# A change to a kernel

A Trainium2 kernel in raw Bass. Each change is traced through the code before it is run; then its result is given, and at the end why.

## The inputs

From the reference program:

~~~python
D_MODEL = 1024
BATCH = 1
SEQ = 512
DEPTH = 2
GRID_W = 64
CTX_LEN = 256
HEAD_DIM = 64
NA_HEADS = 4
NA_WIN_R = 8
NA_WIN_C = 16
NA_QCB = 16
NA_BAND = 32
FNET_GROUPS = 4
FNET_GROUP_DIM = 64
SWA_HEADS = 4
SWA_KV_HEADS = 2
SWA_WINDOW = 128
SWA_BLOCK = 128
HGRN_HEADS = 4
HGRN_DK = 64
HGRN_DV = 64
HGRN_CHUNK = 64
ROPE_THETA = 10000.0
EPS = 1e-6
W_A = NA_HEADS * HEAD_DIM
W_B = FNET_GROUPS * FNET_GROUP_DIM
W_C = SWA_HEADS * HEAD_DIM
W_C_KV = SWA_KV_HEADS * HEAD_DIM
W_DK = HGRN_HEADS * HGRN_DK
W_DV = HGRN_HEADS * HGRN_DV
D_MIX = W_A + W_B + W_C + W_DV
IN_SPLITS = (W_A, W_A, W_A, W_B, W_C, W_C_KV, W_C_KV, W_DK, W_DK, W_DK, W_DV, W_DV)
D_IN = sum(IN_SPLITS)
D_FF = -(-8 * D_MODEL // (3 * 256)) * 256
kernel_name = "hybrid_natten_fnet_swa_hgrn2_dit"
F32 = jnp.float32
_drawn_inputs = setup_inputs
def setup_inputs(seed: int = 0) -> dict:
    key = jax.random.key(seed)
    ks = jax.random.split(key, 20)
    nrm = lambda k, shape, s: jax.random.normal(k, shape, F32) * s
    return {
        'x': nrm(ks[0], (BATCH, SEQ, D_MODEL), 1.0),
        'c': nrm(ks[1], (BATCH, D_MODEL), 1.0),
        'ctx': nrm(ks[2], (BATCH, CTX_LEN, D_MODEL), 1.0),
        'c_ctx': nrm(ks[3], (D_MODEL,), 1.0),
        'w_ada': nrm(ks[4], (DEPTH, D_MODEL, 6 * D_MODEL), 0.5 * D_MODEL ** -0.5),
        'b_ada': nrm(ks[5], (DEPTH, 6 * D_MODEL), 0.02),
        'g_pre_mix': 1.0 + nrm(ks[6], (DEPTH, D_MODEL), 0.1),
        'g_post_mix': 1.0 + nrm(ks[7], (DEPTH, D_MODEL), 0.1),
        'g_pre_ffn': 1.0 + nrm(ks[8], (DEPTH, D_MODEL), 0.1),
        'g_post_ffn': 1.0 + nrm(ks[9], (DEPTH, D_MODEL), 0.1),
        'w_in': nrm(ks[10], (DEPTH, D_MODEL, D_IN), D_MODEL ** -0.5),
        'w_out': nrm(ks[11], (DEPTH, D_MIX, D_MODEL), D_MIX ** -0.5),
        'na_rpb': nrm(ks[12], (DEPTH, NA_HEADS, 2 * NA_WIN_R - 1, 2 * NA_WIN_C - 1), 0.2),
        'w_fnet': nrm(ks[13], (DEPTH, W_B, W_B), W_B ** -0.5),
        'swa_sink': nrm(ks[14], (DEPTH, SWA_HEADS), 1.0),
        'hgrn_lb_logits': nrm(ks[15], (2, DEPTH, W_DK), 1.0),
        'hgrn_norm_g': 1.0 + nrm(ks[16], (DEPTH, W_DV), 0.1),
        'w_ffn_in': nrm(ks[17], (DEPTH, D_MODEL, 2 * D_FF), D_MODEL ** -0.5),
        'w_ffn_out': nrm(ks[18], (DEPTH, D_FF, D_MODEL), D_FF ** -0.5),
    }
def setup_inputs(seed=0):
    import zlib
    import numpy as np
    out = dict(_drawn_inputs(seed))
    spreads = {}
    factors = {'na_rpb': 8.0, 'swa_sink': 8.0, 'hgrn_lb_logits': 3.341}
    for name, (base, spread) in spreads.items():
        noise = np.random.default_rng([zlib.crc32(name.encode()), seed]).standard_normal(out[name].shape)
        drawn = base * np.exp(spread * noise) if base else spread * noise
        out[name] = __import__('jax').numpy.asarray(drawn.astype(out[name].dtype))
    for name, factor in factors.items():
        out[name] = (out[name] * factor).astype(out[name].dtype)
    return out
~~~

## The kernel

This version passes the check below. Parts that the changes do not touch are left out, as marked.

~~~python
from contextlib import ExitStack
import numpy as np
import concourse.bass as bass
from concourse import mybir
from concourse.alu_op_type import AluOpType as ALU
ACT = mybir.ActivationFunctionType
AX_X = mybir.AxisListType.X
F32 = mybir.dt.float32
F32R = mybir.dt.float32r
U8 = mybir.dt.uint8
P = 128
D = 1024
NC = D // P
LAT, CTX = 512, 256
TOK = LAT + CTX
DEPTH = 2
DFF = 2816
GRID_W, ROWS = 64, LAT // 64
HD = 64
EPS = 1e-6
NEG = -1e30
SCALE = HD ** -0.5
KA, VA, KS, VS, FF, FB, IV, QA, UB, QS, QD, GD = 0, 2, 4, 5, 6, 8, 10, 12, 14, 16, 18, 20
N_PROJ, N_PROJ_CTX = 22, 12
FFN_CHUNKS = (8, 8, 6)
# ... lines 26 to 31 stand in the diff
BAND = 32
BAND0 = (0, 8, 24, 32)
LEVELS = 7
KEYS = 640
STREAMS = ((0, LAT, 0), (LAT, TOK, 1))
def tile_counts(layer):
    g = layer * 49
    at = {"proj": g}
    g += N_PROJ // 2
    at["wout"] = g
    g += N_OUT // 2
    for p, kc in enumerate(FFN_CHUNKS):
# ... lines 44 to 56 left out
def hybrid_kernel(nc, xT, cvec, wstream, adaT, badaT, gT, rpb, wf, sink, lbT, hgT, dftL, dftC, dftD, rotm,
                  rope, swamask, namask, lvmask, sqc, out):
    with ExitStack() as ctx:
        def sem(name):
            return ctx.enter_context(nc.semaphore(name))
        top = [(nc.sbuf_base + 63) // 64 * 64]
        ctx.enter_context(nc.sbuf_tensor("arena", [P, 212_600], U8))
# ... lines 64 to 66 left out
        def at(name, shape, dt, base, off=0):
            return nc.alloc_sbuf_tensor_at(name, shape, dt, offset=base + off)
        CH = TOK * 4
        r_x, r_h, r_big, r_f = region(NC * CH), region(2 * NC * CH), region(N_PROJ * CH), region(NC * CH)
# ... lines 71 to 76 left out
        u_t = at("u_t", [P, N_PROJ, TOK], F32, r_big)
        hid_hi = at("hid_hi", [P, 8, TOK], F32R, r_big)
        hid_lo = at("hid_lo", [P, 8, TOK], F32R, r_big, 8 * CH)
        sq = at("sq", [P, 2, TOK], F32, r_big, 16 * CH)
        tmp = at("tmp", [P, 2, TOK], F32, r_big, 18 * CH)
        lnms = at("lnms", [P, TOK], F32, r_big, 20 * CH)
        rstd = at("rstd", [P, TOK], F32, r_big, 21 * CH)
        f_t = at("f_t", [P, NC, TOK], F32, r_f)
# ... lines 85 to 90 stand in the diff
        def small(name, shape, dt=F32):
            n = int(np.prod(shape[1:])) * (4 if dt == F32 else 1)
            small_top[0] += (n + 31) // 32 * 32
            assert small_top[0] <= 5700
            return at(name, shape, dt, r_sm, small_top[0] - (n + 31) // 32 * 32)
        consts = small("consts", [P, 3, P])
        ones, ident, blockones = consts[:, 0], consts[:, 1], consts[:, 2]
        ada_c = [small(f"ada_c{l}", [P, N_ADA, 2]) for l in range(DEPTH)]
# ... lines 99 to 105 left out
        eps_c = small("eps_c", [P, 1])
        sinks = small("sinks", [P, DEPTH, 4])
        sink8 = small("sink8", [P, DEPTH, 4])
        lbc = small("lbc", [P, 2, DEPTH, 2])
        lb = small("lb", [P, 2, 2])
        lb1 = small("lb1", [P, 2, 2])
        lbt = small("lbt", [P, 2, 2, 2])
# ... lines 113 to 135 left out
        sw_m = at("sw_m", [P, 3, 640], F32, r_h, 23488)
        sw_v = at("sw_v", [P, 6, P], F32, r_h, 31168)
        sw_cs = at("sw_cs", [P, 2, LAT], F32, r_big, 16 * CH - 4608)
        sw_r = at("sw_r", [P, P], F32, r_big, 16 * CH - 512)
# ... lines 140 to 149 left out
        hmask_f = at("hmask_f", [P, 2 * LEVELS, P], F32, r_big, QA * CH)
        hms = at("hms", [P, TOK], F32, r_h, 44800)
        ps = [ctx.enter_context(nc.psum_tensor(f"ps{i}", [P, 1024], F32)) for i in range(4)]
        ps_out = [ps[3][:, 0:512], ps[3][:, 512:1024]]
        ps_v = ps[2][:, 512:1024]
        raw_ld = [sem(f"raw_loaded{u}") for u in range(2)]
        w_hi_done, w_lo_done = sem("w_hi_done"), sem("w_lo_done")
        blk_done = sem("block_product_done")
        bank_free = [sem(f"block_bank_free{u}") for u in range(2)]
        hid_hi_done, hid_lo_done = sem("hid_hi_done"), sem("hid_lo_done")
        ada_ld = [sem(f"ada_loaded{u}") for u in range(2)]
        ada_done, ada_copied = sem("ada_products_done"), sem("ada_copied")
        s_in, s_cin, s_cb = sem("inputs_loaded"), sem("c_loaded"), sem("c_activated")
# ... lines 163 to 168 stand in the diff
        hhi_ready, hlo_ready = sem("h_hi_ready"), sem("h_lo_ready")
        x_upd, pn_m = sem("x_updated"), sem("post_norm_scaled")
        mix_done = sem("mixer_done")
        fn_ld, fn_a, fn_abe = sem("fnet_loaded"), sem("fnet_channels"), sem("fnet_channels_copied")
        fn_t, fn_te, fn_o = sem("fnet_tokens"), sem("fnet_tokens_copied"), sem("fnet_out")
        at_ld, rope_ld = sem("swa_masks_loaded"), sem("rope_tables_loaded")
        na_ld = [sem(f"na_bias_loaded{u}") for u in range(2)]
        na_mask = sem("na_mask_loaded")
        na_bias, na_st = sem("na_bias_ready"), sem("na_block_staged")
        sw_st = sem("swa_queries_staged")
        at_pre, at_pre_c = sem("attention_v_transposed"), sem("attention_v_copied")
        rope_p, rope_d = sem("rope_rotated"), sem("rope_done")
        at_s, at_n, at_p = sem("scores"), sem("score_max"), sem("probs")
        at_t, at_tc, at_pv = sem("probs_transposed"), sem("probs_t_copied"), sem("pv_done")
        at_q, at_o = sem("probs_scaled"), sem("attention_out_copied")
        nv_t, nv_c = sem("na_v_transposed"), sem("na_v_copied")
        hg_ld, hg_gate, hg_init = sem("hgrn_masks_loaded"), sem("hgrn_gates"), sem("hgrn_init")
        hg_v, hg_vc = sem("hgrn_v_transposed"), sem("hgrn_v_copied")
        hg_a, hg_m, hg_u = sem("hgrn_att"), sem("hgrn_att_masked"), sem("hgrn_level_up")
        hg_mc = sem("hgrn_masks_converted")
        hg_f, hg_q = sem("hgrn_gates_bounded"), sem("hgrn_queries")
        hg_kt, hg_ktc = sem("hgrn_k_transposed"), sem("hgrn_k_copied")
        hg_ds, hg_st, hg_o = sem("hgrn_ds"), sem("hgrn_states"), sem("hgrn_out")
        hg_sq, hg_ms, hg_rs, hg_end = sem("hgrn_sq"), sem("hgrn_ms"), sem("hgrn_rstd"), sem("hgrn_pair_done")
        block = ctx.enter_context(nc.Block())
        TP = [tile_counts(l) for l in range(DEPTH)]
        full = [l < DEPTH - 1 for l in range(DEPTH)]
        width = [TOK if f else LAT for f in full]
        MIXERS = 4
        phases = [(kind, l) for l in range(DEPTH) for kind in ("na", "swa")]
        unit0, tile0 = {}, {}
        nu = nt = 0
        for ph in phases:
# ... lines 202 to 220 stand in the diff
                        off = (l * 15 + 7 - rq) * 4 * RPB_W + BAND0[cb] - 16 * cb + RPB_PAD
# ... lines 222 to 231 stand in the diff
            sp.dma_start(out.rearrange("(c p) t -> p c t", p=P), x[:, :, 0:LAT]).then_inc(s_out, 16)
            sp.wait_ge(s_out, 16)
        @block.gpsimd
        def _(pool):
            def ada_loads(p0, n):
# ... lines 237 to 243 stand in the diff
                pool.memset(hqz[1][64:128, :, 0], 0.0)
                pool.memset(hqz[1][0:64, :, 1], 0.0)
                for p in range(2):
                    n = 2 * l + p
                    qz = hqz[p]
                    pool.wait_ge(hg_gate, n + 1)
                    tot = [u_t[:, FF + p, :], u_t[:, FB + p, :]]
                    for d in range(2):
                        if l:
                            pool.wait_ge(hg_f, 2 * p + d + 1)
                        for h in range(2):
                            a = slice(64 * h, 64 * h + 64)
                            ins = pool.tensor_tensor(qz[a, d, h, 0:T], u_t[a, QD + p, 0:T], tot[d][a, 0:T], ALU.mult)
                        ins.then_inc(hg_q, 1)
                    off = 0
                    for i in range(LEVELS):
                        m = 1 << i
                        nq = T // (2 * m)
                        for d in range(2):
# ... lines 263 to 267 left out
                            for h in range(2):
                                r = slice(64 * h, 64 * h + 64)
                                a = tot[d][r].rearrange("p (n two) -> p n two", two=2)[:, 0:nq, d]
                                q = qz[r, d, h, 0:T].rearrange("p (n two m) -> p n two m", two=2, m=m)[:, :, 1 - d]
                                ins = pool.tensor_tensor(q, q, a.unsqueeze(2).to_broadcast([64, nq, m]), ALU.mult)
# ... lines 273 to 282 stand in the diff
            pool.dma_start(gcol[:], gT).then_inc(s_in, 16)
# ... lines 284 to 302 stand in the diff
                for cb in range(4):
                    if cb >= 2:
                        pool.wait_ge(at_s, unit0["na", l] + 4 * (cb - 1))
                    pool.wait_ge(na_st, 5 * l + cb + 1)
                    for p in range(2):
# ... lines 308 to 315 stand in the diff
                            a = slice(64 * h, 64 * h + 64)
                            ins = pool.tensor_copy(na_q[a, cb % 2, p, h].rearrange("p (r c) -> p r c", c=16),
                                                   backwards(q[a, :, 16 * cb:16 * cb + 16]))
                    if full[l] and cb == 3:
                        for h in range(2):
                            a = slice(64 * h, 64 * h + 64)
# ... lines 322 to 329 stand in the diff
                    for h in range(2):
                        a = slice(64 * h, 64 * h + 64)
                        ins = pool.tensor_copy(qz[a, :, h, LAT:TOK], u_t[a, QS:QS + 2, LAT:TOK])
# ... lines 333 to 341 stand in the diff
            def link(ins):
                chain[0] += 1
                ins.then_inc(act_chain, 1)
                act.wait_ge(act_chain, chain[0])
            def split_hi(g, u):
                act.wait_ge(raw_ld[u], 16 * g + 32)
                act.wait_ge(blk_done, 2 * g + (u + 1))
                act.activation(w_hi[:, u].rearrange("p c n -> p (c n)"), raw[:, u], ACT.Copy).then_inc(w_hi_done, 1)
            def copy_phase(g0, n, dst, b0, T):
                with act.Fori(0, n) as i:
                    for u in range(2):
                        act.wait_ge(blk_done, 2 * i + (2 * g0 + u + 1))
                        act.activation(dst[:, 2 * i + (b0 + u), 0:T], ps[u][:, 0:T], ACT.Copy)\
                           .then_inc(bank_free[u], 1)
# ... lines 356 to 361 left out
            def ffn_in(g0, q0, n, T):
                with act.Fori(0, n) as i:
                    act.wait_ge(blk_done, 2 * i + (2 * g0 + 1))
                    act.wait_ge(bank_free[1], i + (g0 + 1))
                    act.activation(tmp[:, 0, 0:T], ps[0][:, 0:T], ACT.Silu).then_inc(bank_free[0], 1)
                    split_hi(i + g0, 0)
                    split_hi(i + g0, 1)
                    act.wait_ge(bank_free[1], i + (g0 + 2))
                    act.activation(hid_hi[:, i, 0:T], tmp[:, 1, 0:T], ACT.Copy).then_inc(hid_hi_done, 1)
            nsq, nn = [0], [0]
            def mean_square(src, T, ready):
                for c in range(NC):
                    ready(c)
                    if nsq[0] >= 2:
# ... lines 376 to 384 stand in the diff
                    for lo, hi, v in STREAMS[:2 if T == TOK else 1]:
                        act.wait_ge(scaled, nn[0] + 1)
                        nn[0] += 1
                        act.activation(h_hi[:, c, lo:hi], tmp[:, c % 2, lo:hi], ACT.Identity,
                                       bias=col_sh[:, c, v:v + 1]).then_inc(hhi_ready, 1)
            def attention(kind, l):
# ... lines 391 to 393 left out
                if kind == "swa":
                    act.wait_ge(mix_done, MIXERS * l + 2)
                else:
                    act.wait_ge(mix_done, MIXERS * l + 1)
                for s in range(U + 2):
                    if s >= 2:
# ... lines 400 to 404 left out
                        act.activation(pt_sb[:, v % 2, 0:n], ps[2][:, 0:n], ACT.Copy).then_inc(at_tc, 1)
                    if s < U:
# ... lines 407 to 413 left out
                        act.activation(p_sb[:, s % 3, KEYS - n:last], s_sb[:, s % 4, KEYS - n:last], ACT.Exp,
                                       bias=nb[:, s % 4:s % 4 + 1], scale=SCALE,
                                       accum_out=sums[:, s % 4:s % 4 + 1]).then_inc(at_p, 1)
            for u in range(2):
                act.sem_inc(bank_free[u], 1)
            act.wait_ge(s_cin, 32)
            act.activation(c_b[:].rearrange("p v d -> p (v d)"), c_b[:].rearrange("p v d -> p (v d)"),
                           ACT.Silu).then_inc(s_cb, 1)
# ... lines 422 to 435 stand in the diff
                    copy_phase(tp["proj"], N_PROJ_CTX // 2, u_t, 0, TOK)
                    copy_phase(tp["proj"] + N_PROJ_CTX // 2, (N_PROJ - N_PROJ_CTX) // 2, u_t, N_PROJ_CTX, LAT)
                for j in range(T // P):
                    act.wait_ge(fn_a, sum(width[:l]) // P + j + 1)
                    act.activation(fn_ab[:, j], ps[j % 2][:, 0:512], ACT.Copy).then_inc(fn_abe, 1)
                for blk in (QD, QD + 1, GD, GD + 1):
                    act.activation(u_t[:, blk, 0:T], u_t[:, blk, 0:T], ACT.Silu)
                attention("na", l)
                attention("swa", l)
                act.wait_ge(mix_done, MIXERS * l + 3)
                for p in range(2):
                    for d in range(2):
                        fz = u_t[:, (FF, FB)[d] + p, :]
                        link(act.activation(hk[p][:, d], fz, ACT.Sigmoid, scale=-1.0))
                        ins = act.activation(fz, fz, ACT.Sigmoid)
                    ins.then_inc(hg_gate, 1)
                for p in range(2):
# ... lines 453 to 455 left out
                    for d in range(2):
                        act.wait_ge(hg_kt, 2 * n + d + 1)
                        act.activation(hkt[:, d], ps[d][:, 0:TOK], ACT.Copy).then_inc(hg_ktc, 1)
                    act.wait_ge(hg_o, n + 1)
                    act.activation(hkt[:, 0, 0:T], ps[3][:, 0:T], ACT.Square).then_inc(hg_sq, 1)
                    act.wait_ge(hg_ms, n + 1)
                    link(act.activation(hms[:, 0:T], ps[2][:, 0:T], ACT.Ln, bias=eps_c[:, 0:1], scale=1.0 / HD))
                    act.activation(hkt[:, 1, 0:T], hms[:, 0:T], ACT.Exp, scale=-0.5).then_inc(hg_rs, 1)
                act.wait_ge(mix_done, MIXERS * l + 4)
                for c in range(NC):
                    act.activation(h_hi[:, c, 0:T], f_t[:, c, 0:T], ACT.Copy).then_inc(hhi_ready, 1)
# ... lines 467 to 473 stand in the diff
                    if p == 0:
                        copy_phase(tp["out", p], N_OUT // 2, f_t, 0, T)
                    else:
                        last = l == DEPTH - 1 and p == len(FFN_CHUNKS) - 1
# ... lines 478 to 484 stand in the diff
                for w, r, first, last in ((w_hi, rhs_hi, k == 0, False), (w_hi, rhs_lo, False, False),
                                          (w_lo, rhs_hi, False, k == kc - 1)):
                    for lo, hi, _ in STREAMS[:2 if T == TOK else 1]:
                        mm = pe.matmul(ps[u][:, lo:hi], w[:, u, k], r[:, k, lo:hi], start=first, stop=last)
                return mm
            def product_phase(g0, n, rhs_hi, rhs_lo, kc, T, ready=None):
                if ready:
                    for u in range(2):
                        pe.wait_ge(w_lo_done, 2 * g0 + u + 1)
                        pe.wait_ge(bank_free[u], g0 + 1)
                    for k in range(kc):
                        ready(k)
                        for u in range(2):
                            mm = passes(u, k, rhs_hi, rhs_lo, kc, T)
                            if k == kc - 1:
                                mm.then_inc(blk_done, 1)
                with pe.Fori(1 if ready else 0, n) as i:
                    for u in range(2):
                        pe.wait_ge(w_lo_done, 2 * i + (2 * g0 + u + 1))
                        pe.wait_ge(bank_free[u], i + (g0 + 1))
                        for k in range(kc):
                            mm = passes(u, k, rhs_hi, rhs_lo, kc, T)
                        mm.then_inc(blk_done, 1)
            nsq = [0]
            def mean_square(T):
                for c in range(NC):
                    pe.wait_ge(sq_ready, nsq[0] + 1)
                    for lo, hi, _ in STREAMS[:2 if T == TOK else 1]:
# ... lines 513 to 518 stand in the diff
                done = sum(width[:l]) // P
                for j in range(T // P):
                    if j >= 2:
                        pe.wait_ge(fn_abe, done + j - 1)
                    for b in range(2):
                        mm = pe.matmul(ps[j % 2][:, 256 * b:256 * b + 256], u_t[:, UB + b, P * j:P * j + P],
                                       fn_d[:], start=True, stop=True)
                    mm.then_inc(fn_a, 1)
                pe.wait_ge(fn_abe, done + T // P)
                for b in range(2):
                    for lo, hi, m, tab in ((0, LAT, 4, fn_l), (LAT, TOK, 2, fn_c))[:2 if T == TOK else 1]:
                        for j in range(m):
                            for part in range(2):
                                mm = pe.matmul(ps[b][:, lo:hi],
                                               fn_ab[:, lo // P + j, 256 * b + P * part:256 * b + P * part + P],
                                               tab[:, j, part], start=j + part == 0, stop=j == m - 1 and part == 1)
                    mm.then_inc(fn_t, 1)
                pe.wait_ge(fn_te, 2 * (l + 1))
                for n in range(2):
                    for lo, hi, _ in STREAMS[:2 if T == TOK else 1]:
                        for b in range(2):
                            mm = pe.matmul(ps[2 + n][:, lo:hi], fn_w[:, b, P * n:P * n + P], fn_f[:, b, lo:hi],
                                           start=b == 0, stop=b == 1)
                    mm.then_inc(fn_o, 1)
            def attention(kind, l):
# ... lines 544 to 617 left out
                else:
                    for j in range(6):
                        mm = pe.transpose(ps[2][:, P * j:P * j + P], u_t[:, VS, P * j:P * j + P], ident)
                    mm.then_inc(at_pre, 1)
                    pe.wait_ge(rope_ld, 32 * (l + 1))
# ... lines 623 to 639 left out
            def level_products(slot, qz, hk, d, m, T):
                for c in range(T // P):
                    q = qz[:, d, :, P * c:P * c + P].rearrange("p h (n two m) -> p h n two m", two=2, m=m)
                    mm = pe.matmul(slot[:, P * c:P * c + P].rearrange("p (h n m) -> p h n m", h=2, m=m),
                                   hk[:, d, P * c:P * c + P], q[:, :, :, 1 - d], start=True, stop=True)
# ... lines 645 to 651 stand in the diff
                    pe.wait_ge(hg_init, n + 1)
                    if p:
                        pe.wait_ge(hg_ktc, 2 * n)
                    for h in range(2):
                        for c in range(T // P):
                            mm = pe.matmul(ps[h][:, P * c:P * c + P], ho[64 * h:64 * h + 64, P * c:P * c + P],
                                           u_t[64 * h:64 * h + 64, QD + p, P * c:P * c + P], start=True, stop=True)
# ... lines 659 to 667 stand in the diff
                        if i:
                            pe.wait_ge(hg_u, 14 * n + j - 1)
                        if j == 2:
                            pe.wait_ge(hg_vc, n + 1)
                        else:
                            pe.wait_ge(hg_m, m0 + (j + 1 if j < 2 else 2 * j - 2))
                        level_products(ps[j % 3], hqz[p], hk[p], d, 1 << i, T).then_inc(hg_a, 1)
                    for d in range(2):
                        pe.wait_ge(hg_u, 14 * n + 12 + d + 1)
                        pe.wait_ge(hg_m, m0 + 30)
                        for c in range(6):
                            mm = pe.transpose(ps[d][:, P * c:P * c + P], hk[p][:, d, P * c:P * c + P], ident)
                        mm.then_inc(hg_kt, 1)
                    pe.wait_ge(hg_vc, n + 1)
                    for d in range(2):
# ... lines 683 to 685 left out
                        for j, c in enumerate(ORDER[d][:5]):
                            mm = pe.matmul(ps[2][:, P * j:P * j + P], hkt[:, d, P * c:P * c + P], hv[:, c],
                                           start=True, stop=True)
                        mm.then_inc(hg_ds, 1)
# ... lines 690 to 705 left out
                    mm.then_inc(hg_o, 1)
                    pe.wait_ge(hg_sq, n + 1)
                    for lo, hi, _ in STREAMS[:2 if T == TOK else 1]:
                        mm = pe.matmul(ps[2][:, lo:hi], blockones, hkt[:, 0, lo:hi], start=True, stop=True)
                    mm.then_inc(hg_ms, 1)
# ... lines 711 to 715 left out
            for l in range(DEPTH):
                tp, T = TP[l], width[l]
                if l == 0:
                    pe.wait_ge(s_in, 16 * 7)
                mean_square(TOK)
                ready = chunks_split(2)
                if full[l]:
                    product_phase(tp["proj"], N_PROJ // 2, h_hi, h_lo, NC, TOK, ready)
                else:
                    product_phase(tp["proj"], N_PROJ_CTX // 2, h_hi, h_lo, NC, TOK, ready)
                    product_phase(tp["proj"] + N_PROJ_CTX // 2, (N_PROJ - N_PROJ_CTX) // 2, h_hi, h_lo, NC, LAT)
                for u in range(2):
                    pe.wait_ge(bank_free[u], tp["wout"] + 1)
                fourier(l)
                attention("na", l)
# ... lines 731 to 737 stand in the diff
                    done = l * 22 + sum(FFN_CHUNKS[:p])
# ... lines 739 to 745 stand in the diff
            def link(ins):
                chain[0] += 1
                ins.then_inc(dve_chain, 1)
                dve.wait_ge(dve_chain, chain[0])
            def split_lo(g, u):
                dve.wait_ge(w_hi_done, 2 * g + (u + 3))
                dve.tensor_tensor(w_lo[:, u].rearrange("p c n -> p (c n)"), raw[:, u],
                                  w_hi[:, u].rearrange("p c n -> p (c n)").bitcast(F32), ALU.subtract)\
                   .then_inc(w_lo_done, 1)
            def ada_pair(q, l, ql):
                dve.wait_ge(ada_copied, q + 1)
                for u in range(2):
                    dve.wait_ge(ada_ld[u], 16 * q + 16)
                    for v in range(2):
                        dve.wait_ge(ada_done, 4 * q + (2 * u + v + 1))
                        dve.tensor_tensor_reduce(ps[3][:], ada_w[:, u], c_b[:, v], 1.0, 0.0, ALU.mult, ALU.add,
                                                 ada_t[:, u, v:v + 1]).then_inc(ada_done, 1)
                dve.wait_ge(ada_done, 4 * q + 5)
                dst = ada_c[l][:].rearrange("p n v -> p (n v)")[:, bass.ds(4 * ql, 4)]
                dve.tensor_copy(dst, ada_t[:].rearrange("p u v -> p (u v)")).then_inc(ada_copied, 1)
            def lo_phase(g0, n, ada=None, add=False, T=TOK, last=False):
                def body(i, split):
                    for u in range(2):
                        if add:
                            dve.wait_ge(blk_done, 2 * i + (2 * g0 + u + 1))
                            dst = f_t[:, 2 * i + u, 0:T]
                            dve.tensor_tensor(dst, dst, ps[u][:, 0:T], ALU.add).then_inc(bank_free[u], 1)
                        if split:
                            split_lo(i + g0, u)
                    if ada:
                        ada_pair(i + ada[0], ada[1], i + ada[2])
                with dve.Fori(0, n - last) as i:
                    body(i, True)
                if last:
                    body(n - 1, False)
# ... lines 781 to 801 left out
            def pre_norm(l, sh, sc, g, T):
                cols(l, sh, col_sh)
                cols(l, sc, col_sc)
                link(dve.scalar_tensor_tensor(col_gs[:], col_sc[:], 1.0, gain(l, g), ALU.add, ALU.mult))
                nrs[0] += 1
                dve.wait_ge(rstd_ready, nrs[0])
                st = STREAMS[:2 if T == TOK else 1]
                for c in range(NC + 1):
                    if c >= 2:
                        dve.wait_ge(hlo_ready, nlo[0])
                    if c < NC:
                        for lo, hi, v in st:
                            dve.scalar_tensor_tensor(tmp[:, c % 2, lo:hi], x[:, c, lo:hi], col_gs[:, c, v:v + 1],
                                                     rstd[:, lo:hi], ALU.mult, ALU.mult).then_inc(scaled, 1)
                    if c:
                        for lo, hi, v in st:
                            nhi[0] += 1
                            nlo[0] += 1
                            dve.wait_ge(hhi_ready, nhi[0])
                            dve.scalar_tensor_tensor(h_lo[:, c - 1, lo:hi], tmp[:, (c - 1) % 2, lo:hi],
                                                     col_sh[:, c - 1, v:v + 1], h_hi[:, c - 1, lo:hi].bitcast(F32),
                                                     ALU.add, ALU.subtract).then_inc(hlo_ready, 1)
                dve.wait_ge(hlo_ready, nlo[0])
# ... lines 825 to 951 left out
            def hgrn(l):
# ... lines 953 to 967 left out
                for p in range(2):
# ... lines 969 to 1003 left out
                    for d in range(2):
                        dve.wait_ge(hg_ds, 2 * n + d + 1)
                        for j, c in enumerate(ORDER[d][:5]):
                            ds = ps[2][:, P * j:P * j + P]
                            if j == 0:
                                link(dve.tensor_copy(hst[:, d, 1], ds))
                            else:
                                link(dve.scalar_tensor_tensor(hst[:, d, j + 1], hst[:, d, j], tot[d][:, c:c + 1], ds,
                                                              ALU.mult, ALU.add))
                        dve.sem_inc(hg_st, 1)
                    if p == 0:
                        key_sum(l, 1)
                    dve.wait_ge(hg_rs, n + 1)
                    link(dve.scalar_tensor_tensor(hatt[:, 0, 0:T], ps[3][:, 0:T], hgain[:, l, p:p + 1], hkt[:, 1, 0:T],
                                                  ALU.mult, ALU.mult))
# ... lines 1019 to 1051 stand in the diff
                    dve.wait_ge(fn_t, 2 * l + b + 1)
                    dve.tensor_copy(fn_f[:, b, 0:T], ps[b][:, 0:T]).then_inc(fn_te, 1)
                for n in range(2):
                    dve.wait_ge(fn_o, 2 * l + n + 1)
                    ins = dve.tensor_copy(f_t[:, 2 + n, 0:T], ps[2 + n][:, 0:T])
                ins.then_inc(mix_done, 1)
                attention("na", l)
                attention("swa", l)
                hgrn(l)
                for c in range(NC):
                    nhi[0] += 1
                    nlo[0] += 1
# ... lines 1064 to 1078 stand in the diff
ORDER = ((4, 5, 0, 1, 2, 3), (5, 4, 3, 2, 1, 0))
def _tile(w):
    t = np.zeros((P, NC, P), w.dtype)
    t[:, :w.shape[0] // P] = w.reshape(-1, P, P).transpose(1, 0, 2)
# ... lines 1083 to 1114 left out
    rope = np.stack([np.cos(pos * freq[:, None]), np.sin(pos * freq[:, None])], 1).astype(f)
# ... lines 1116 to 1120 left out
    for cb in range(4):
# ... lines 1122 to 1132 left out
    squares = np.stack([np.ones((P, P)), np.eye(P), np.kron(np.eye(2), np.ones((HD, HD)))]).astype(f)
# ... lines 1134 to 1162 left out
~~~

## The check

Each version is built for the chip and then run in the instruction-level simulator with its race detector on. The run must end, and the outputs must be finite and agree with the reference within bounds. A version can fail by a data race, a semaphore race, a deadlock, NaN or inf, wrong values, a read of memory that it has not written, or a refusal by the build. The simulator fills memory that was never written with NaN and refuses most reads of bytes that still belong to an earlier tile. The race detector takes semaphore waits and drains, with what follows from them, as order. Queue order serves between TensorE's matmuls and transposes, except in the row-tile case below; on another engine it does not order a compute instruction's write after an earlier compute instruction's read, whatever the distance. It also counts as data races, when nothing orders them, two engines on one PSUM bank and 32-partition quadrant, reads included; two matmuls from different row tiles of one tiling mode into one bank and quadrant; and two Pool instructions in which different Q7 cores both read or both write the same 16 partitions, the cores being counted from each operand's start partition. A wait on an engine's compute instruction covers its earlier compute instructions. Most reads of SBUF or PSUM bytes last written under another tensor's name are refused, padding included.

## Change 1, to the kernel above

~~~diff
--- before.py
+++ after.py
@@ -26,6 +26,7 @@
 N_OUT = NC
 SH1, SC1, GT1, SH2, SC2, GT2 = (NC * i for i in range(6))
 N_ADA = 6 * NC
+ADA_FIRST = (SC1 + NC) // 2
 G_PRE_MIX, G_POST_MIX, G_PRE_FFN, G_POST_FFN = range(4)
 RPB_W = 64
 RPB_PAD = 16
@@ -85,6 +86,7 @@
         raw = at("raw", [P, 2, D], F32, r_w)
         w_hi = at("w_hi", [P, 2, NC, P], F32R, r_w, 2 * D * 4)
         w_lo = at("w_lo", [P, 2, NC, P], F32R, r_w, 4 * D * 4)
+        ada_0 = [at("ada_0a", [P, 12, D], F32, r_big), at("ada_0b", [P, 4, D], F32, r_f)]
         ada_w = at("ada_w", [P, 2, D], F32, r_ada)
         c_b = at("c_b", [P, 2, D], F32, r_cb)
         small_top = [0]
@@ -163,6 +165,9 @@
         s_out = sem("output_stored")
         consts_done = sem("small_consts_done")
         dve_chain, act_chain, pool_chain = sem("dve_chain"), sem("act_chain"), sem("pool_chain")
+        sq_sum = sem("squares_summed")
+        ada_0_ld = [sem(f"ada_first_loaded{k}") for k in range(ADA_FIRST)]
+        ada_0_done = sem("ada_first_done")
         sq_ready, sq_used = sem("squares_ready"), sem("squares_used")
         rstd_ready = sem("rstd_ready")
         scaled = sem("scaled_ready")
@@ -202,19 +207,30 @@
             unit0[ph], tile0[ph] = nu, nt
             tiles = attention_plan(*ph)
             nu, nt = nu + 4 * len(tiles), nt + len(tiles)
+        def first_units(k):
+            return ada_0[0][:, 2 * k:2 * k + 2] if k < 6 else ada_0[1][:, 2 * k - 12:2 * k - 10]
         @block.sync
         def _(sp):
-            for u in range(2):
-                sp.dma_start(raw[:, u], wstream[u]).then_inc(raw_ld[u], 16)
+            for v in range(2):
+                sp.dma_start(c_b[:, v], bass.AP(cvec.tensor, v * D, [[0, P], [1, D]])).then_inc(s_cin, 16)
+            for k in range(ADA_FIRST):
+                sp.dma_start(first_units(k), adaT[2 * k:2 * k + 2].rearrange("u p d -> p u d")).then_inc(ada_0_ld[k], 16)
+                if k == ADA_FIRST // 2:
+                    for u in range(2):
+                        sp.dma_start(raw[:, u], wstream[u]).then_inc(raw_ld[u], 16)
             def stream(g0, g1):
                 with sp.Fori(g0, g1) as g:
                     for u in range(2):
                         sp.wait_ge(w_lo_done, 2 * g + (u - 1))
                         sp.dma_start(raw[:, u], wstream[2 * g + u]).then_inc(raw_ld[u], 16)
-            def na_tables(l):
+            def mixer_tables(l):
                 sp.wait_ge(blk_done, 2 * TP[l]["wout"])
                 sp.dma_start(na_m[:], namask).then_inc(na_mask, 16)
                 for cb in range(4):
+                    if cb == 2:
+                        sp.wait_ge(mix_done, MIXERS * l + 1)
+                        sp.dma_start(sw_r[:], rotm).then_inc(rope_ld, 16)
+                        sp.dma_start(sw_cs[:], rope).then_inc(rope_ld, 16)
                     if cb >= 2:
                         sp.wait_ge(na_bias, 4 * l + cb - 1)
                     for rq in range(ROWS):
@@ -222,10 +238,13 @@
                         src = bass.AP(rpb.tensor, off, [[1, 16], [RPB_W, 4 * ROWS], [1, BAND]])
                         dst = na_r[16 * rq:16 * rq + 16, cb % 2].rearrange("p (n c) -> p n c", c=BAND)
                         sp.dma_start(dst, src).then_inc(na_ld[cb % 2], 16)
+                sp.wait_ge(mix_done, MIXERS * l + 2)
+                sp.dma_start(sw_m[:], swamask).then_inc(at_ld, 16)
+                sp.dma_start(hmask_f[:], lvmask).then_inc(hg_ld, 16)
             first = 1
             for l in range(DEPTH):
                 stream(first, TP[l]["wout"] + 2)
-                na_tables(l)
+                mixer_tables(l)
                 first = TP[l]["wout"] + 2
             stream(first, N_PAIRS)
             sp.wait_ge(x_upd, 2 * DEPTH * NC)
@@ -237,7 +256,22 @@
                 with pool.Fori(p0, p0 + n) as q:
                     for u in range(2):
                         pool.wait_ge(ada_done, 4 * q + (2 * u - 1))
-                        pool.dma_start(ada_w[:, u], adaT[2 * q + u]).then_inc(ada_ld[u], 16)
+                        pool.dma_start(ada_w[:, u], adaT[2 * q + (2 * ADA_FIRST + u)]).then_inc(ada_ld[u], 16)
+            chain = [0]
+            def link(ins):
+                chain[0] += 1
+                ins.then_inc(pool_chain, 1)
+                pool.wait_ge(pool_chain, chain[0])
+            def squares(g0, b0, n, T):
+                for b in range(b0, min(b0 + n, N_OUT - 1)):
+                    pool.wait_ge(bank_free[b % 2], g0 + b // 2 + 2)
+                    f = f_t[:, b, 0:T]
+                    ins = pool.tensor_tensor(sq[:, 1 if b == 0 else 0, 0:T], f, f, ALU.mult)
+                    link(ins)
+                    if b:
+                        link(pool.tensor_tensor(sq[:, 1, 0:T], sq[:, 1, 0:T], sq[:, 0, 0:T], ALU.add))
+                    if b == N_OUT - 2:
+                        pool.sem_inc(sq_sum, 1)
             def hgrn_queries(l):
                 T = width[l]
                 pool.wait_ge(hg_mc, l + 1)
@@ -273,10 +307,6 @@
                             ins.then_inc(hg_q, 1)
                             tot[d] = ha[:, d, off:off + TOK // (2 * m)]
                         off += TOK // (2 * m)
-            for v in range(2):
-                pool.dma_start(c_b[:, v], bass.AP(cvec.tensor, v * D, [[0, P], [1, D]])).then_inc(s_cin, 16)
-            for u in range(2):
-                pool.dma_start(ada_w[:, u], adaT[u]).then_inc(ada_ld[u], 16)
             pool.dma_start(x[:], xT.rearrange("(c p) t -> p c t", p=P)).then_inc(s_in, 16)
             pool.dma_start(consts[:], sqc.rearrange("k p n -> p k n")).then_inc(s_in, 16)
             pool.dma_start(bada[:], badaT).then_inc(s_in, 16)
@@ -284,19 +314,20 @@
             pool.dma_start(sinks[:], bass.AP(sink.tensor, 0, [[0, P], [4, DEPTH], [1, 4]])).then_inc(s_in, 16)
             pool.dma_start(lbc[:], lbT).then_inc(s_in, 16)
             pool.dma_start(hgain[:], hgT).then_inc(s_in, 16)
-            ada_loads(1, 8)
+            for u in range(2):
+                pool.dma_start(ada_w[:, u], adaT[2 * ADA_FIRST + u]).then_inc(ada_ld[u], 16)
             for l in range(DEPTH):
                 if l:
                     pool.wait_ge(x_upd, 2 * l * NC)
+                else:
+                    pool.wait_ge(ada_0_done, 4 * ADA_FIRST)
                 pool.dma_start(fn_d[:], dftD).then_inc(fn_ld, 16)
                 pool.dma_start(fn_l[:], dftL).then_inc(fn_ld, 16)
                 pool.dma_start(fn_c[:], dftC).then_inc(fn_ld, 16)
                 pool.dma_start(fn_w[:], wf[l]).then_inc(fn_ld, 16)
                 if l == 0:
-                    ada_loads(9, 11)
+                    ada_loads(1, 11)
                 pool.wait_ge(mix_done, MIXERS * l + 1)
-                pool.dma_start(sw_r[:], rotm).then_inc(rope_ld, 16)
-                pool.dma_start(sw_cs[:], rope).then_inc(rope_ld, 16)
                 for z in (na_q[64:128, :, :, 0], na_q[0:64, :, :, 1], na_qc[64:128, :, 0], na_qc[0:64, :, 1]):
                     ins = pool.memset(z, 0.0)
                 ins.then_inc(na_st, 1)
@@ -308,8 +339,7 @@
                         v = u_t[:, VA + p, 0:LAT].rearrange("p (r c) -> p r c", c=GRID_W)
                         ins = pool.tensor_copy(na_vs[:, cb % 2, p].rearrange("p (r c) -> p r c", c=BAND),
                                                v[:, :, BAND0[cb]:BAND0[cb] + BAND])
-                    ins.then_inc(pool_chain, 1)
-                    pool.wait_ge(pool_chain, 4 * l + cb + 1)
+                    link(ins)
                     for p in range(2):
                         q = u_t[:, QA + p, 0:LAT].rearrange("p (r c) -> p r c", c=GRID_W)
                         for h in range(2):
@@ -322,8 +352,6 @@
                             ins = pool.tensor_copy(na_qc[a, :, h], u_t[a, QA:QA + 2, LAT:TOK])
                     ins.then_inc(na_st, 1)
                 pool.wait_ge(mix_done, MIXERS * l + 2)
-                pool.dma_start(sw_m[:], swamask).then_inc(at_ld, 16)
-                pool.dma_start(hmask_f[:], lvmask).then_inc(hg_ld, 16)
                 pool.memset(qz[64:128, :, 0], 0.0)
                 ins = pool.memset(qz[0:64, :, 1], 0.0)
                 if full[l]:
@@ -333,9 +361,15 @@
                 ins.then_inc(sw_st, 1)
                 pool.wait_ge(mix_done, MIXERS * l + 3)
                 hgrn_queries(l)
+                tp, T = TP[l], width[l]
                 if l == 0:
-                    ada_loads(20, 4)
-                    ada_loads(24, 24)
+                    for i in range(N_OUT // 2):
+                        ada_loads(12 + i, 1)
+                        squares(tp["wout"], 2 * i, 2, T)
+                    ada_loads(16, 24)
+                else:
+                    squares(tp["wout"], 0, N_OUT, T)
+                squares(tp["out", len(FFN_CHUNKS) - 1], 0, N_OUT, T)
         @block.scalar
         def _(act):
             chain = [0]
@@ -376,9 +410,15 @@
                         act.wait_ge(sq_used, nsq[0] - 1)
                     act.activation(sq[:, c % 2, 0:T], src[:, c, 0:T], ACT.Square).then_inc(sq_ready, 1)
                     nsq[0] += 1
+                inverse_root(T)
+            def inverse_root(T):
                 act.wait_ge(sq_used, nsq[0])
                 link(act.activation(lnms[:, 0:T], ps[2][:, 0:T], ACT.Ln, bias=eps_c[:, 0:1], scale=1.0 / D))
                 act.activation(rstd[:, 0:T], lnms[:, 0:T], ACT.Exp, scale=-0.5).then_inc(rstd_ready, 1)
+            def late_mean_square(T):
+                act.activation(lnms[:, 0:T], f_t[:, NC - 1, 0:T], ACT.Square).then_inc(sq_ready, 1)
+                nsq[0] += 1
+                inverse_root(T)
             def pre_norm(T, ready):
                 mean_square(x, T, ready)
                 for c in range(NC):
@@ -422,14 +462,14 @@
             for u in range(2):
                 act.wait_ge(raw_ld[u], 16)
                 act.activation(w_hi[:, u].rearrange("p c n -> p (c n)"), raw[:, u], ACT.Copy).then_inc(w_hi_done, 1)
-            act.wait_ge(consts_done, 1)
-            act.activation(lbt[:], lbt[:], ACT.Exp).then_inc(consts_done, 1)
             for l in range(DEPTH):
                 tp, T = TP[l], width[l]
                 if l == 0:
                     act.wait_ge(s_in, 16 * 7)
+                    act.wait_ge(consts_done, 1)
+                    pre_norm(TOK, lambda c: None)
                     act.wait_ge(consts_done, 2)
-                    pre_norm(TOK, lambda c: None)
+                    act.activation(lbt[:], lbt[:], ACT.Exp).then_inc(consts_done, 1)
                     copy_phase(tp["proj"], N_PROJ // 2, u_t, 0, TOK)
                 else:
                     pre_norm(TOK, lambda c: act.wait_ge(x_upd, 2 * l * NC - NC + c + 1))
@@ -467,7 +507,7 @@
                 copy_phase(tp["wout"], N_OUT // 2, f_t, 0, T)
                 act.wait_ge(bank_free[0], tp["wout"] + N_OUT // 2 + 1)
                 act.wait_ge(bank_free[1], tp["wout"] + N_OUT // 2 + 1)
-                mean_square(f_t, T, lambda c: None)
+                late_mean_square(T)
                 pre_norm(T, lambda c: act.wait_ge(x_upd, 2 * l * NC + c + 1))
                 for p, kc in enumerate(FFN_CHUNKS):
                     ffn_in(tp["in", p], 0, kc, T)
@@ -478,7 +518,7 @@
                         splits_only(tp["out", p], N_OUT // 2, last)
                 act.wait_ge(bank_free[0], tp["end"] + 1)
                 act.wait_ge(bank_free[1], tp["end"] + 1)
-                mean_square(f_t, T, lambda c: None)
+                late_mean_square(T)
         @block.tensor
         def _(pe):
             def passes(u, k, rhs_hi, rhs_lo, kc, T):
@@ -513,6 +553,15 @@
                         mm = pe.matmul(ps[2][:, lo:hi], ones, sq[:, c % 2, lo:hi], start=c == 0, stop=c == NC - 1)
                     mm.then_inc(sq_used, 1)
                     nsq[0] += 1
+            late = [0]
+            def late_mean_square(T):
+                late[0] += 1
+                for j, (ready, count, src) in enumerate(((sq_sum, late[0], sq[:, 1]), (sq_ready, nsq[0] + 1, lnms))):
+                    pe.wait_ge(ready, count)
+                    for lo, hi, _ in STREAMS[:2 if T == TOK else 1]:
+                        mm = pe.matmul(ps[2][:, lo:hi], ones, src[:, lo:hi], start=j == 0, stop=j == 1)
+                mm.then_inc(sq_used, 1)
+                nsq[0] += 1
             def fourier(l):
                 T = width[l]
                 pe.wait_ge(fn_ld, 64 * (l + 1))
@@ -645,7 +694,12 @@
                 return mm
             def hgrn(l):
                 T = width[l]
+                def values(p):
+                    for c in range(6):
+                        mm = pe.transpose(ps[2][:, P * c:P * c + P], u_t[:, IV + p, P * c:P * c + P], ident)
+                    mm.then_inc(hg_v, 1)
                 pe.wait_ge(mix_done, MIXERS * l + 3)
+                values(0)
                 for p in range(2):
                     n = 2 * l + p
                     m0 = 30 * n
@@ -659,9 +713,7 @@
                         mm.then_inc(hg_a, 1)
                     if p:
                         pe.wait_ge(hg_rs, n)
-                    for c in range(6):
-                        mm = pe.transpose(ps[2][:, P * c:P * c + P], u_t[:, IV + p, P * c:P * c + P], ident)
-                    mm.then_inc(hg_v, 1)
+                        values(1)
                     for j in range(2 * LEVELS):
                         i, d = j // 2, j % 2
                         pe.wait_ge(hg_q, 16 * n + j + 1)
@@ -731,7 +783,7 @@
                 attention("swa", l)
                 hgrn(l)
                 product_phase(tp["wout"], N_OUT // 2, h_hi, h_lo, NC, T, chunks_split(1))
-                mean_square(T)
+                late_mean_square(T)
                 mean_square(T)
                 ready = chunks_split(2 if full[l] else 1)
                 for p, kc in enumerate(FFN_CHUNKS):
@@ -739,7 +791,7 @@
                     product_phase(tp["in", p], kc, h_hi, h_lo, NC, T, None if p else ready)
                     product_phase(tp["out", p], N_OUT // 2, hid_hi, hid_lo, kc, T,
                                   lambda k: pe.wait_ge(hid_lo_done, done + k + 2))
-                mean_square(T)
+                late_mean_square(T)
         @block.vector
         def _(dve):
             chain = [0]
@@ -1019,33 +1071,46 @@
                     link(dve.tensor_tensor(f_t[:, 6 + p, 0:T], hatt[:, 0, 0:T], u_t[:, GD + p, 0:T], ALU.mult))
                     dve.sem_inc(hg_end, 1)
                 dve.sem_inc(mix_done, 1)
+            def gate_bounds():
+                dve.tensor_scalar(sink8[:], sinks[:], 1.0 / SCALE, None, ALU.mult)
+                link(dve.tensor_tensor(lb[:], lbc[:, :, 0], lbc[:, :, 1], ALU.max))
+                for j in range(2):
+                    ins = dve.tensor_tensor(lbt[:, j], lbc[:, :, j], lb[:], ALU.subtract)
+                ins.then_inc(consts_done, 1)
+                dve.wait_ge(consts_done, 3)
+                link(dve.tensor_tensor(lb1[:], lbt[:, 0], lbt[:, 1], ALU.add))
+                link(dve.reciprocal(lb1[:], lb1[:]))
+                link(dve.tensor_tensor(lb[:], lbt[:, 1], lb1[:], ALU.mult))
+                link(dve.tensor_tensor(lb1[:], lbt[:, 0], lb1[:], ALU.mult))
             dve.memset(eps_c[:], EPS)
             for count in (hid_hi_done, hid_lo_done, ada_done, ada_copied):
                 dve.sem_inc(count, 1)
-            dve.wait_ge(s_in, 16 * 7)
-            dve.tensor_scalar(sink8[:], sinks[:], 1.0 / SCALE, None, ALU.mult)
-            link(dve.tensor_tensor(lb[:], lbc[:, :, 0], lbc[:, :, 1], ALU.max))
-            for j in range(2):
-                ins = dve.tensor_tensor(lbt[:, j], lbc[:, :, j], lb[:], ALU.subtract)
-            ins.then_inc(consts_done, 1)
-            dve.wait_ge(consts_done, 2)
-            link(dve.tensor_tensor(lb1[:], lbt[:, 0], lbt[:, 1], ALU.add))
-            link(dve.reciprocal(lb1[:], lb1[:]))
-            link(dve.tensor_tensor(lb[:], lbt[:, 1], lb1[:], ALU.mult))
-            link(dve.tensor_tensor(lb1[:], lbt[:, 0], lb1[:], ALU.mult))
+            dve.sem_inc(consts_done, 1)
+            dve.wait_ge(s_cb, 1)
+            for k in range(2 * ADA_FIRST):
+                if k % 2 == 0:
+                    dve.wait_ge(ada_0_ld[k // 2], 16)
+                for v in range(2):
+                    if 2 * k + v:
+                        dve.wait_ge(ada_0_done, 2 * k + v)
+                    dve.tensor_tensor_reduce(ps[3][:], first_units(k // 2)[:, k % 2], c_b[:, v], 1.0, 0.0, ALU.mult,
+                                             ALU.add, ada_c[0][:, k, v:v + 1]).then_inc(ada_0_done, 1)
             for u in range(2):
                 dve.wait_ge(w_hi_done, u + 1)
                 dve.tensor_tensor(w_lo[:, u].rearrange("p c n -> p (c n)"), raw[:, u],
                                   w_hi[:, u].rearrange("p c n -> p (c n)").bitcast(F32), ALU.subtract)\
                    .then_inc(w_lo_done, 1)
-            dve.wait_ge(s_cb, 1)
-            with dve.Fori(0, 9) as q:
-                ada_pair(q, 0, q)
+            dve.wait_ge(s_in, 16 * 7)
+            dve.wait_ge(ada_0_done, 4 * ADA_FIRST)
             for l in range(DEPTH):
                 tp, T = TP[l], width[l]
-                dve.wait_ge(ada_copied, 10 if l == 0 else 49)
+                if l:
+                    dve.wait_ge(ada_copied, 41)
                 pre_norm(l, SH1, SC1, G_PRE_MIX, TOK)
-                lo_phase(tp["proj"], N_PROJ // 2, ada=(9, 0, 9) if l == 0 else None)
+                if l == 0:
+                    ada_pair(0, 0, 8)
+                    gate_bounds()
+                lo_phase(tp["proj"], N_PROJ // 2, ada=(1, 0, 9) if l == 0 else None)
                 for u in range(2):
                     dve.wait_ge(bank_free[u], tp["wout"] + 1)
                 for b in range(2):
@@ -1064,15 +1129,15 @@
                     dve.wait_ge(hhi_ready, nhi[0])
                     dve.tensor_tensor(h_lo[:, c, 0:T], f_t[:, c, 0:T], h_hi[:, c, 0:T].bitcast(F32),
                                       ALU.subtract).then_inc(hlo_ready, 1)
-                lo_phase(tp["wout"], N_OUT // 2, ada=(20, 0, 20) if l == 0 else None)
+                lo_phase(tp["wout"], N_OUT // 2, ada=(12, 0, 20) if l == 0 else None)
                 if l == 0:
-                    dve.wait_ge(ada_copied, 25)
+                    dve.wait_ge(ada_copied, 17)
                 post_norm(l, GT1, G_POST_MIX, T)
                 pre_norm(l, SH2, SC2, G_PRE_FFN, T)
                 for p, kc in enumerate(FFN_CHUNKS):
-                    a = (24 + 12 * p, 1, 12 * p) if l == 0 and p < 2 else None
+                    a = (16 + 12 * p, 1, 12 * p) if l == 0 and p < 2 else None
                     ffn_in(tp["in", p], l * 22 + sum(FFN_CHUNKS[:p]), kc, T, a)
-                    a = (32 + 12 * p, 1, 12 * p + 8) if l == 0 and p < 2 else None
+                    a = (24 + 12 * p, 1, 12 * p + 8) if l == 0 and p < 2 else None
                     lo_phase(tp["out", p], N_OUT // 2, ada=a, add=p > 0, T=T,
                              last=l == DEPTH - 1 and p == len(FFN_CHUNKS) - 1)
                 post_norm(l, GT2, G_POST_FFN, T)
~~~

### Trace

1. The hunks, in order.
- `ADA_FIRST = (8 + 8) // 2 = 8`.
- New tensors `ada_0a` [P,12,D] in `r_big` and `ada_0b` [P,4,D] in `r_f`.
- New semaphores `sq_sum`, eight `ada_0_ld`, `ada_0_done`.
- SP: loads `c_b`, eight unit pairs, `raw`; takes over `sw_r`, `sw_cs`, `sw_m`, `hmask_f`.
- Pool: `adaT` index shifted by 16; `link`, `squares` (reads `f_t`, writes `sq`); new `ada_loads` ranges; `fn_*` loads behind `ada_0_done`.
- ScalarE: `inverse_root`, `late_mean_square` (writes `lnms`); `consts_done` waits at 1 and 2; the `lbt` Exp moves.
- TensorE: `late_mean_square` into `ps[2]`; `values(0)` moves earlier.
- VectorE: `gate_bounds`; `sem_inc(consts_done)`; 32 reduces through `ps[3]` into `ada_c[0]`; pair numbers shifted by 8.

2. Do the new tensors overlap live data? `ada_0a` takes 12 × 4096 = 49152 bytes, and `sq` starts at 16 × 3072 = 49152, so they touch without overlapping. `ada_0b` takes 16384 of the 24576 bytes of `r_f`. `first_units(5)` is units 10:12 of the first tensor, `first_units(7)` is 2:4 of the second. `u_t` is written after `blk_done`, which follows `hlo_ready`, which follows `dve.wait_ge(ada_0_done, 4 * ADA_FIRST)`. The placement of `fn_*` is left out; those loads wait for `ada_0_done` 32 as well.

3. First reduces. Each pair has one DMA and its own semaphore at 16. `c_b` is read after `s_cb`. Trip k=0, v=1 waits `ada_0_done` 1; k=15, v=1 waits 31 and raises it to 32. The writes to `ps[3]` are therefore chained, and TensorE's `mean_square` uses `ps[2]`. Columns 0..15 of `ada_c[0]` cover SH1 and SC1.

4. Remaining pairs. q=0 is loaded from `adaT[16 + u]` into slot 8; q=1..11 fill slots 9..19; q=12..15 fill 20..23, after which `ada_copied` is 1 + 16 = 17. Layer 1 uses q=16..23, 24..27, 28..35, 36..39, ending at 41, with last index 2 × 39 + 17 = 95. Pool issues q=0, 1..11, 12..15, 16..39. The counts agree with the waits at 17 and 41.

5. Can the interleave of `ada_loads(12 + i, 1)` and `squares` lock up? The load of q=13 follows squares of blocks 0 and 1, which need product pair 0 of `wout` and its copy; those weights were split in the previous phase. In `body`, `split_lo` for the next pair stands before `ada_pair`, so pair i+1 needs only loads up to 12+i−1. `ada_loads(16, 24)` ends during chunk 1, and the squares of chunk 2 come later. No cycle forms.

6. `squares`. `bank_free` starts at 1 and equals g+2 once pair g is evacuated; b=0 waits g0+2 on bank 0, b=6 waits g0+5. That increment sits on the copy or add that writes `f_t[:, b]`. b=0 writes `sq[:, 1]`; b=1..6 write `sq[:, 0]` and add, each behind `link`. `pool.sem_inc(sq_sum, 1)` follows a `link` wait, so the sum has landed. `sq` covers `u_t` blocks 16 and 17 (QS), finished before `mix_done` reaches 4l+4. TensorE's earlier reads of `sq` precede the `blk_done` that leads to `bank_free`.

7. `late_mean_square`. ScalarE squares block 7 into `lnms` after both `bank_free` waits. TensorE waits `sq_sum` at 1..4 (two per layer) and `sq_ready` at `nsq + 1`; both engines add 1 to `nsq`. The Ln rewrites `lnms` after `sq_used`, which also releases `sq` for the next `mean_square`. Columns 0:512 and 512:768 are different banks, each with its own `start`. Seven blocks plus one give the full sum.

8. Moved table loads. `sw_cs` and `sw_r` occupy bytes 44544..49152, in UB, and keep their wait on `mix_done` 4l+1. `sw_m` and `hmask_f` keep 4l+2. The `na_r` loads for cb=0,1 are issued before the first of these waits, and the Fourier mixer does not depend on cb=2. `values(0)` writes `ps[2]` behind `mix_done` 4l+3; the last readers of `ps[2]` in attention are partly left out.

9. `consts_done` values. 1 comes from `dve.sem_inc`, 2 from the `lbt` subtract, 3 from the Exp. The second increment follows VectorE's `pre_norm`, which waits `rstd_ready`, after ScalarE has passed its wait at 1. VectorE waits 3 before `lo_phase`, and ScalarE needs only value 2 for the Exp. Each wait has a single increment that can meet it.

10. What orders `dve.memset(eps_c[:], EPS)` before its first reader? The reader is `act.activation(lnms[:, 0:T], ps[2][:, 0:T], ACT.Ln, bias=eps_c[:, 0:1], ...)` in layer 0's first `inverse_root`. Before the change ScalarE waited on `ins.then_inc(consts_done, 1)`, attached to a VectorE instruction after the memset, and such a wait covers earlier instructions. That wait is now value 2 and stands after `pre_norm`. The memset carries no increment and no `link`; the next lines are four `sem_inc` calls and `dve.sem_inc(consts_done, 1)`. The Trainium skill, "PSUM — Partial Sum Buffer", classes semaphore operations as sequencer-only instructions and warns that such an increment can fire once earlier instructions are dispatched, before they complete. Value 1 is thus no completion signal for the memset. The data-carrying `sem_inc` calls printed elsewhere (`hg_st`, `hg_end`, `sq_sum`, and `mix_done` at the end of `hgrn`) each follow a `link` wait; this one does not.

11. Is there another path from VectorE to that Ln? ScalarE's earlier waits are `s_cin` 32, `raw_ld` 16, `s_in` 112, `consts_done` 1, and `sq_used`. The first three come from DMAs issued with no wait on VectorE. `sq_used` comes from TensorE, whose printed waits up to then are `s_in` and `sq_ready`. Lines 711 to 715 are left out. In the printed lines the first ScalarE wait on a VectorE engine instruction is `scaled`, which comes after the Ln. The write and the read of `eps_c` are unordered.

12. Weighing. Space, counts, deadlock and the new `sq` and `lnms` traffic close in steps 2 to 9. The open fault is `eps_c`: a VectorE write and a ScalarE read linked only by a sequencer increment, met in layer 0's first norm on every schedule. The memset will finish long before the Ln in time, so values should be right and an unwritten read is unlikely; the detector judges by waits. The remaining doubt is whether it credits `sem_inc` with the memset before it. The forecast is a data race on `eps_c`.

Verdict before the run: it fails with a data race (chance of passing: 27 in 100).

### Result

The version failed with a data race.

~~~text
RaceCondition: Single-core race (core 0)
READ(eps_c_77) without proper synchronization with prior op WRITE(eps_c_77) which is DVE instruction #1, but this READ is only synchronized with DVE instructions through #0.
Prior Instruction I-7315 : DVE Memset out=[dt.float32@eps_c_77_set:[[1, 128], [1, 1]]] mode=Const constant=897988541 
Current Instruction I-983 : ACT Activation wait:S[squares_used]>=8 out=[dt.float32@lnms_57_set:[[768, 128], [1, 768]]] in=[dt.float32@ps2_set:[[1024, 128], [1, 768]], dt.float32@eps_c_77_set:[[1, 128], [1, 1]], 0.0009765625, 0] func=ActivationFunctionType.Ln  update:S[act_chain]++1
~~~

## Trying a fix

Step 10 found this fault. DVE instruction #1, I-7315, is the `eps_c` memset with no increment; ACT's I-983, waiting for `squares_used` 8, is the first Ln. Putting value 1 of `consts_done` on the memset supplies completion and replaces the bare `sem_inc`.

~~~diff
--- before.py
+++ after.py
@@ -1083,8 +1083,7 @@
                 link(dve.tensor_tensor(lb[:], lbt[:, 1], lb1[:], ALU.mult))
                 link(dve.tensor_tensor(lb1[:], lbt[:, 0], lb1[:], ALU.mult))
-            dve.memset(eps_c[:], EPS)
+            dve.memset(eps_c[:], EPS).then_inc(consts_done, 1)
             for count in (hid_hi_done, hid_lo_done, ada_done, ada_copied):
                 dve.sem_inc(count, 1)
-            dve.sem_inc(consts_done, 1)
             dve.wait_ge(s_cb, 1)
             for k in range(2 * ADA_FIRST):
~~~

ScalarE's wait for value 1 now covers the memset before the Ln. The count stays 1, 2, 3: the `lbt` subtract still comes after `rstd_ready`, and the Exp supplies 3. The other bare increments only seed counters. The main risk is a second race in the moved loads or the Pool squares, hidden because the first Ln stopped the run early; the printed waits appear to order both. Chance of passing: 85 in 100.

The patched version passed the check.

The patched version passed, which bears out the cause; it was not run on a chip. The patch cures the fault and gives up nothing of the change. The forecast's "The other bare increments only seed counters" holds for the four beside the memset, but not for `hg_st`, `hg_end`, `sq_sum` and the bare `mix_done` increment that ends VectorE's `hgrn`, which announce data. Each of those stands behind a `link` wait, so the printed lines show no other place to mend.

## Why change 1 failed

The rule comes from the Trainium skill, "PSUM — Partial Sum Buffer": the sequencer waits only for earlier instructions to be dispatched, so an increment that is to signal completion is put on the producing instruction, or on a drain. In the check, a wait on a later compute instruction of the same engine serves too. Before the change, ScalarE waited ahead of `pre_norm` for the increment on the `lbt` subtract, which covered the bare memset too.

A chip would also lack the ordering, but the Ln sits behind input loads, eight squares and their matmuls, so a stale read is unlikely (not run).

The trace in hindsight. Steps 10 and 11 decided it and hold. Step 11 left TensorE's lines 711 to 715 unseen; the message shows that they supply no order for this pair. The doubt in step 12 is settled: the detector does not credit `sem_inc` with the memset before it. Steps 2 and 8 rested partly on left-out lines (placement of `fn_*`, last readers of `ps[2]`); the patched version keeps that code and passed, so the check finds no fault there. "The memset will finish long before the Ln" in step 12 is a timing guess, not run. The trace named no second fault, and the run showed none.

To carry over. When a change moves a `then_inc` later or replaces it by a bare `sem_inc`, list every earlier unsignalled write on that engine which the old wait covered, and check that each reader still waits, directly or through other engines' waits, on an increment attached to an engine instruction at or after the write, or on a drain after it, or on a `sem_inc` that stands behind a wait on such an increment, as `sq_sum` does.
